# A change to a kernel

A Trainium2 kernel in raw Bass. Each change is traced through the code before it is run; then its result is given, and at the end why.

## The inputs

From the reference program:

~~~python
D_MODEL = 1024
BATCH = 1
SEQ = 512
DEPTH = 2
N_MIXERS = 2
N_SSM_LAYERS = (DEPTH + 1) // 2
N_ATTN_LAYERS = DEPTH // 2
SSM_EXPAND = 2
D_INNER = SSM_EXPAND * D_MODEL
SSM_HEAD_DIM = 64
SSM_HEADS = D_INNER // SSM_HEAD_DIM
SSM_GROUPS = 8
SSM_STATE = 128
SSM_CONV = 4
SSM_CHUNK = 128
SSM_CONV_DIM = D_INNER + 2 * SSM_GROUPS * SSM_STATE
SSM_IN_DIM = 2 * D_INNER + 2 * SSM_GROUPS * SSM_STATE + SSM_HEADS
ATTN_HEAD_DIM = 64
ATTN_HEADS = D_MODEL // (2 * ATTN_HEAD_DIM)
ATTN_V_DIM = 2 * ATTN_HEAD_DIM
Q_BLOCK = 128
D_FF = 2816
FFN_CONV = 3
RMS_EPS = 1e-6
kernel_name = "hybrid_ssd_diffattn_convffn"
_drawn_inputs = setup_inputs
def setup_inputs(seed: int = 0) -> dict:
    key = jax.random.key(seed)
    ks = jax.random.split(key, 24)
    f32 = jnp.float32
    def nrm(k, shape, scale):
        return jax.random.normal(k, shape, f32) * scale
    NS, NA = N_SSM_LAYERS, N_ATTN_LAYERS
    dt0 = jnp.exp(jax.random.uniform(ks[4], (NS, SSM_HEADS), f32, math.log(1e-3), math.log(1e-1)))
    return {
        "x": nrm(ks[0], (BATCH, SEQ, D_MODEL), 1.0),
        "ssm_w_in": nrm(ks[1], (NS, D_MODEL, SSM_IN_DIM), D_MODEL ** -0.5),
        "ssm_conv_w": nrm(ks[2], (NS, SSM_CONV, SSM_CONV_DIM), SSM_CONV ** -0.5),
        "ssm_conv_b": nrm(ks[3], (NS, SSM_CONV_DIM), 0.02),
        "ssm_dt_bias": dt0 + jnp.log(-jnp.expm1(-dt0)),
        "ssm_A_log": jnp.log(jax.random.uniform(ks[5], (NS, SSM_HEADS), f32, 1.0, 16.0)),
        "ssm_D": 1.0 + nrm(ks[6], (NS, SSM_HEADS), 0.1),
        "ssm_norm_g": 1.0 + nrm(ks[7], (NS, D_INNER), 0.1),
        "ssm_w_out": nrm(ks[8], (NS, D_INNER, D_MODEL), D_INNER ** -0.5),
        "attn_w_qkv": nrm(ks[9], (NA, D_MODEL, 3 * D_MODEL), D_MODEL ** -0.5),
        "attn_lambda_q1": nrm(ks[10], (NA, ATTN_HEAD_DIM), 0.1),
        "attn_lambda_k1": nrm(ks[11], (NA, ATTN_HEAD_DIM), 0.1),
        "attn_lambda_q2": nrm(ks[12], (NA, ATTN_HEAD_DIM), 0.1),
        "attn_lambda_k2": nrm(ks[13], (NA, ATTN_HEAD_DIM), 0.1),
        "attn_subln_g": 1.0 + nrm(ks[14], (NA, ATTN_V_DIM), 0.1),
        "attn_w_out": nrm(ks[15], (NA, D_MODEL, D_MODEL), D_MODEL ** -0.5),
        "norm_mix_pre": 1.0 + nrm(ks[16], (DEPTH, D_MODEL), 0.1),
        "norm_mix_post": 1.0 + nrm(ks[17], (DEPTH, D_MODEL), 0.1),
        "norm_ffn_pre": 1.0 + nrm(ks[18], (DEPTH, D_MODEL), 0.1),
        "norm_ffn_post": 1.0 + nrm(ks[19], (DEPTH, D_MODEL), 0.1),
        "ffn_w_up": nrm(ks[20], (DEPTH, D_MODEL, 2 * D_FF), D_MODEL ** -0.5),
        "ffn_conv_w": nrm(ks[21], (DEPTH, FFN_CONV, 2 * D_FF), FFN_CONV ** -0.5),
        "ffn_conv_b": nrm(ks[22], (DEPTH, 2 * D_FF), 0.02),
        "ffn_w_down": nrm(ks[23], (DEPTH, D_FF, D_MODEL), D_FF ** -0.5),
    }
def setup_inputs(seed=0):
    import zlib
    import numpy as np
    out = dict(_drawn_inputs(seed))
    spreads = {}
    factors = {}
    for name, (base, spread) in spreads.items():
        noise = np.random.default_rng([zlib.crc32(name.encode()), seed]).standard_normal(out[name].shape)
        drawn = base * np.exp(spread * noise) if base else spread * noise
        out[name] = __import__('jax').numpy.asarray(drawn.astype(out[name].dtype))
    for name, factor in factors.items():
        out[name] = (out[name] * factor).astype(out[name].dtype)
    return out
~~~

## The kernel

This version passes the check below. Parts that the changes do not touch are left out, as marked.

~~~python
import math
from contextlib import ExitStack, contextmanager
import numpy as np
import concourse.bass as bass
from concourse import mybir
F32 = mybir.dt.float32
F32R = mybir.dt.float32r
ALU = mybir.AluOpType
ACT = mybir.ActivationFunctionType
AX = mybir.AxisListType
P = 128
S = 512
NB = S // P
D = 1024
KC = D // P
# ... lines 16 to 38 left out
class Phase:
    def __init__(self, units, chunks, width, kind, prev):
        self.units, self.chunks, self.width, self.kind, self.prev = units, chunks, width, kind, prev
        self.U0 = prev.U0 + prev.units if prev else 0
        self.Q0 = prev.Q0 + prev.chunks if prev else 0
        self.before = {"in": 0, "out": 0}
        if prev:
            self.before = dict(prev.before)
            self.before[prev.kind] += prev.chunks
def phases():
    made, prev = [], None
    for units, chunks, width, kind in (
# ... lines 51 to 54 left out
        prev = Phase(units, chunks, width, kind, prev)
        made.append(prev)
    return made
class Chain:
    def __init__(self, sem):
        self.sem, self.n, self.dyn = sem, 0, 0
    def __call__(self, ins):
        ins.then_inc(self.sem, 1)
# ... lines 63 to 67 left out
        first = self.n
# ... lines 69 to 73 left out
def trunk(nc, x_in, w_mix, w_sout, w_up0, w_dn0, w_qkv, w_aout, w_up1, w_dn1, params, lam_in, out):
    ctx = ExitStack()
    with ctx:
        MIX, SOUT, UP0, DN0, QKV, AOUT, UP1, DN1 = PH = phases()
        dram_of = dict(zip(PH, (w_mix, w_sout, w_up0, w_dn0, w_qkv, w_aout, w_up1, w_dn1)))
        def sb(name, shape, dt=F32, scope=ctx):
            return scope.enter_context(nc.sbuf_tensor(name, shape, dt))
        def sem(name):
            return ctx.enter_context(nc.semaphore(name))
# ... lines 83 to 105 left out
        sq = sb("sq", [P, 2, S])
# ... lines 107 to 109 left out
        with ExitStack() as lap:
            mbuf = sb("mbuf", [P, KC, S], scope=lap)
# ... lines 112 to 179 left out
            at = sb("at", [P, NB, S], scope=att)
# ... lines 181 to 192 left out
        b_x = ctx.enter_context(nc.psum_tensor("b_x", [P, 2, S], F32))
        b_cb = ctx.enter_context(nc.psum_tensor("b_cb", [P, S], F32))
        b_y = ctx.enter_context(nc.psum_tensor("b_y", [P, 2, S], F32))
        scores_in = (b_x, b_y)
        b_tr, b_pv = b_cb, b_norm
        scratch = nc.dram_tensor("scratch", [2, HS, S], F32).ap()
        par_in, lam_in_s, x_in_s = sem("par_in"), sem("lam_in_s"), [sem(f"x_in{m}") for m in range(KC)]
        raw_in, first_in = [sem("raw_in0"), sem("raw_in1")], [sem(f"first_in{j}") for j in range(4)]
        own_in = sem("own_in")
        acs_out, ecs_out, acs_in, ecs_in = sem("acs_out"), sem("ecs_out"), sem("acs_in"), sem("ecs_in")
        y_sent = sem("y_sent")
        hi_made, lo_made, unit_done = sem("hi_made"), sem("lo_made"), sem("unit_done")
        evac = {"in": sem("evac_in"), "out": sem("evac_out")}
        dve_done = sem("dve_done")
        consts = sem("consts")
        sq_ready, sq_added = sem("sq_ready"), sem("sq_added")
        part_done, part_squared, part_summed = sem("part_done"), sem("part_squared"), sem("part_summed")
        pre_squared, pre_added = sem("pre_squared"), sem("pre_added")
        part_added, part_added_pool = sem("part_added"), sem("part_added_pool")
# ... lines 212 to 217 stand in the diff
        dtv_ready, dtv_back, dt_ready, dt_back = (
            sem("dtv_ready"), sem("dtv_back"), sem("dt_ready"), sem("dt_back"))
        dt_in, dt_exp, al_exp, acs_ready, ecs_ready = (
            sem("dt_in"), sem("dt_exp"), sem("al_exp"), sem("acs_ready"), sem("ecs_ready"))
        dtr_ready, tok_ready, tot_ready, dec_in, dec_exp = (
            sem("dtr_ready"), sem("tok_ready"), sem("tot_ready"), sem("dec_in"), sem("dec_exp"))
        silu_ready = sem("silu_ready")
        trb_ready, trx_ready, cb_ready, st_ready, y_ready = (
            sem("trb_ready"), sem("trx_ready"), sem("cb_ready"), sem("st_ready"), sem("y_ready"))
        btok_ready, skip_ready, col_ready, seg_ready, seg_exp = (
            sem("btok_ready"), sem("skip_ready"), sem("col_ready"), sem("seg_ready"), sem("seg_exp"))
        xw_ready, cbm_ready, prev_ready, m_ready, cs_ready = (
            sem("xw_ready"), sem("cbm_ready"), sem("prev_ready"), sem("m_ready"), sem("cs_ready"))
        y_gated, ysq_ready, ysq_added, y_normed = (
            sem("y_gated"), sem("ysq_ready"), sem("ysq_added"), sem("y_normed"))
        yhi_ready, ylo_ready = sem("yhi_ready"), sem("ylo_ready")
        table_in = sem("table_in")
        gate_ready, hb_ready, hhi_ready, hlo_ready = (
            sem("gate_ready"), sem("hb_ready"), sem("hhi_ready"), sem("hlo_ready"))
        s_ready, s_taken, mx_ready, p_ready, a_ready, tr_ready, tr_copied = (
            sem("s_ready"), sem("s_taken"), sem("mx_ready"), sem("p_ready"),
            sem("a_ready"), sem("tr_ready"), sem("tr_copied"))
        pv_ready, ob_ready, on_ready, ohi_ready, olo_ready = (
            sem("pv_ready"), sem("ob_ready"), sem("on_ready"), sem("ohi_ready"), sem("olo_ready"))
        lam_dots, lam_exps, dist_made = sem("lam_dots"), sem("lam_exps"), sem("dist_made")
# ... lines 243 to 260 left out
        def slot_of(ph, j):
            return (ph.U0 + j) % 2
        def halves_of(ph, j, first=False):
            if first and ph in WIDE and j < 4:
                own = ((ax_hi, ax_lo), (ay_hi, ay_lo)) if ph is QKV else ((fx_hi, fx_lo), (fy_hi, fy_lo))
                hi, lo = own[j // 2]
                return hi[:, j % 2, :], lo[:, j % 2, :]
            if first and (ph is MIX and j == 2 or ph is SOUT and j == 6):
                return own_hi[:], own_lo[:]
            if first and ph is AOUT and j in (2, 3):
                return ax_hi[:, j - 2, 0:ph.width], ax_lo[:, j - 2, 0:ph.width]
            slot = slot_of(ph, j)
            return w_hi[:, slot, 0:ph.width], w_lo[:, slot, 0:ph.width]
        def acc_of(ph, j):
            return bank[(ph.Q0 + j) % 2]
        def first_acc(ph, j):
            return (b_x if j >= 2 else b_y)[:, j % 2, :] if ph in WIDE else acc_of(ph, j)
        def aout_acc(j):
            return b_x[:, j - 2, :] if j in (2, 3) else acc_of(AOUT, j)
        def up_acc(ph, j, first=False):
            if first:
                return first_acc(ph, j)
            return b_x[:, j % 2, :] if j % 4 >= 2 else acc_of(ph, j)
        def raw_of(ph, j, first=False):
            if first and ph is MIX and j == 2:
                return own_raw[:]
            return first_raw[:, j, :] if first and ph in WIDE else raw[:, slot_of(ph, j), 0:ph.width]
        def raw_landed(eng, ph, j, rep):
            if ph in WIDE and isinstance(j, int) and j < 4:
                eng.wait_ge(first_in[j], 16 * (WIDE.index(ph) + 1))
# ... lines 291 to 294 left out
            slot = slot_of(ph, rep)
            apart = 2 * sum(w.U0 <= ph.U0 for w in WIDE)
            if slot == 0 and not (ph is MIX and isinstance(j, int) and j < 2):
                apart += 1
            eng.wait_ge(raw_in[slot], 8 * (ph.U0 + j) + (16 - 8 * slot) - 16 * apart)
        def load_unit(sp, ph, j, rep):
            if ph in WIDE and isinstance(j, int) and j < 4:
                sp.wait_ge(unit_done, ph.prev.U0 + 2)
# ... lines 303 to 307 left out
            slot = slot_of(ph, rep)
            if ph is MIX and isinstance(j, int) and j == 4:
                sp.wait_ge(lo_made, 1)
            elif not (isinstance(j, int) and ph.U0 + j < 2):
                sp.wait_ge(lo_made, ph.U0 + j - 1)
            sp.dma_start(raw[:, slot, 0:ph.width], dram_of[ph][j]).then_inc(raw_in[slot], 16)
        def made_at(ph, j):
            k = PH.index(ph) + 1
            if isinstance(j, int) and ph in WIDE and j < 3:
                return ph.U0 + j
            if isinstance(j, int) and j == ph.units - 1 and k < len(PH) and PH[k] in WIDE:
                return ph.U0 + j + 4
            return ph.U0 + j + 1
        def split_hi(act, ph, j, rep):
            slot, U = slot_of(ph, rep), ph.U0 + j
            first = (ph in WIDE or ph in (AOUT, MIX)) and isinstance(j, int)
            own = ph is SOUT and isinstance(j, int) and j == 6
            raw_landed(act, ph, j, rep)
            if ph is AOUT and first and j in (2, 3):
                act.wait_ge(unit_done, QKV.U0 + 4)
            elif ph is AOUT and first and j in (4, 5):
                act.wait_ge(unit_done, U - 3)
            elif first and ph in WIDE and j < 4:
                act.wait_ge(unit_done, ph.U0 - (2 if j == 3 else 3))
            elif first and ph in WIDE and j in (4, 5):
                act.wait_ge(unit_done, U - 5)
            elif ph is MIX and first and j in (3, 4):
                act.wait_ge(unit_done, 2)
            elif own:
                act.wait_ge(unit_done, MIX.U0 + 3)
            elif not (isinstance(j, int) and U < 3):
                act.wait_ge(unit_done, U - 1)
            nc.scalar.activation(halves_of(ph, j if own else rep, own or first and j < 4)[0], raw_of(ph, rep, first and j < 4),
                                 ACT.Copy).then_inc(hi_made, 1)
        def split_lo(pool, ph, j, rep):
            hi, lo = halves_of(ph, rep, ph is AOUT and isinstance(j, int))
            pool.wait_ge(hi_made, ph.U0 + j + 1)
            nc.gpsimd.tensor_tensor(lo, raw[:, slot_of(ph, rep), 0:ph.width], hi.bitcast(F32),
                                    ALU.subtract).then_inc(lo_made, 1)
        def split_lo_dve(dve, ph, j, rep=None):
            rep = j if rep is None else rep
            first = ph in (MIX, AOUT) + WIDE and isinstance(j, int) and j < 4
            hi, lo = halves_of(ph, rep, first or ph is SOUT and isinstance(j, int) and j == 6)
            dve.wait_ge(hi_made, made_at(ph, j))
            nc.vector.tensor_tensor(lo, raw_of(ph, rep, first), hi.bitcast(F32),
                                    ALU.subtract).then_inc(lo_made, 1)
        def ahead(split, eng, ph, j, rep=None):
            if isinstance(j, int) and j >= ph.units:
                k = PH.index(ph) + 1
                if k < len(PH):
                    split(eng, PH[k], j - ph.units, j - ph.units)
            else:
                split(eng, ph, j, j if rep is None else rep)
        def wait_bank(pe, ph, j):
            pv = ph.prev
            if ph in (DN0, DN1) and isinstance(j, int) and j < 2:
                pe.wait_ge(evac["in"], pv.before["in"] + pv.chunks - 3 + j)
            elif ph is QKV and isinstance(j, int) and j in (4, 5):
                pe.wait_ge(evac["out"], pv.before["out"] + pv.chunks - 5 + j)
            elif isinstance(j, int) and j < 2:
                if pv is not None:
                    pe.wait_ge(evac[pv.kind], pv.before[pv.kind] + pv.chunks - 1 + j)
            else:
                pe.wait_ge(evac[ph.kind], ph.before[ph.kind] + j - 1)
        def wait_up_bank(pe, ph, j):
            pv = ph.prev
            if isinstance(j, int) and j in (4, 5):
                pe.wait_ge(evac["out"], pv.before["out"] + pv.chunks - 5 + j)
            else:
                pe.wait_ge(evac["in"], ph.before["in"] + j - 3)
        def product(acc, slot, c, hi, lo, first, last, weights=None):
            wh, wl = weights or (w_hi[:, slot, :], w_lo[:, slot, :])
            wh, wl = wh[:, c * P:(c + 1) * P], wl[:, c * P:(c + 1) * P]
            nc.tensor.matmul(acc[:], wh, hi, start=first, stop=False)
            nc.tensor.matmul(acc[:], wh, lo, start=False, stop=False)
            return nc.tensor.matmul(acc[:], wl, hi, start=False, stop=last)
        def in_unit(pe, ph, j, rep, turn=None):
            pe.wait_ge(lo_made, ph.U0 + j + 1)
# ... lines 386 to 388 left out
            else:
                wait_bank(pe, ph, j)
                acc = acc_of(ph, rep)
            for c in range(KC):
                last = product(acc, slot_of(ph, rep), c, hn_hi[:, c, :], hn_lo[:, c, :],
# ... lines 394 to 396 left out
            last.then_inc(unit_done, 1)
# ... lines 398 to 421 left out
        def square(act, name, m, rep, src):
# ... lines 423 to 427 left out
            return nc.scalar.activation(sq[:, rep % 2, :], src, ACT.Square)
        def add_square(pool, name, m, rep):
# ... lines 430 to 435 left out
            if isinstance(m, int) and m == 0:
                nc.gpsimd.tensor_copy(ssq[:], sq[:, 0, :]).then_inc(sq_added, 1)
            else:
                nc.gpsimd.tensor_tensor(ssq[:], ssq[:], sq[:, rep % 2, :], ALU.add).then_inc(sq_added, 1)
# ... lines 440 to 442 left out
        def mix_acc(j):
            return {2: b_y[:, 0, :], 5: b_y[:, 0, :], 6: b_y[:, 1, :]}.get(j) if j in (2, 5, 6) else acc_of(MIX, j)[:]
        def first_unit(pe, j, mid={}):
            pe.wait_ge(lo_made, j + 1)
            if j in (3, 5, 7):
                pe.wait_ge(evac["in"], {3: 2, 5: 3, 7: 4}[j])
            for c in range(KC):
                last = product(mix_acc(j), slot_of(MIX, j), c, hn_hi[:, c, :], hn_lo[:, c, :], c == 0, c == KC - 1,
                               halves_of(MIX, j, True))
                if c in mid:
                    mid[c]()
# ... lines 454 to 459 stand in the diff
        def blocks(t):
            return range(t * NB // 2, (t + 1) * NB // 2)
        def hn_no(b, t, m):
            return KC * (2 * b - 1 + t if b else 0) + m + 1
# ... lines 464 to 470 stand in the diff
            pe.wait_ge(part_summed, 2 * (b - 1) + t + 1)
            for k in blocks(t):
                nc.tensor.matmul(part_norm(t)[:, k:k + 1], ssq[:, k * P:(k + 1) * P], mean_rows[:, 0, 0:1],
                                 start=k == blocks(t)[0], stop=False)
            pe.wait_ge(part_squared, 4 * (b - 1) + 2 * t + 2)
            for k in blocks(t):
                last = nc.tensor.matmul(part_norm(t)[:, k:k + 1], sq[:, 1, k * P:(k + 1) * P], mean_rows[:, 0, 0:1],
                                        start=False, stop=k == blocks(t)[-1])
            last.then_inc(stat_ready, 1)
# ... lines 480 to 485 left out
        def pair_pe(pe, ph, b, hi, lo, tiles):
            k0 = 0
            pe.wait_ge(evac["out"], ph.before["out"] + 4)
            pe.wait_ge(evac["in"], ph.before["in"])
            if ph is not AOUT:
                k0 = tiles
                for s in range(2):
                    u = ph.units - 4 + s
# ... lines 494 to 502 stand in the diff
                    u = ph.units - 2 + s
                    if t == 0:
                        pe.wait_ge(lo_made, made_at(ph, u))
                    elif ph is AOUT:
                        wait_bank(pe, ph, 2 * END + s)
# ... lines 508 to 514 stand in the diff
                        if t and s == 0 and c == 5:
                            part_bcast(pe, b, 0)
                    last.then_inc(unit_done if t else part_done, 1)
        def boundary_pe(pe, b, nxt=None):
            if nxt is None:
                part_stat(pe, b, 1)
                part_bcast(pe, b, 1)
                return
            if nxt in WIDE:
                wide_start(pe, b, nxt)
                return
            warm_up(pe)
            def chunk(j, c):
                pe.wait_ge(hnlo_ready, c + 1)
                return product(acc_of(nxt, j), slot_of(nxt, j), c, hn_hi[:, c, :], hn_lo[:, c, :],
                               c == 0, c == KC - 1)
            for j in range(2):
                pe.wait_ge(lo_made, nxt.U0 + j + 1)
                for c in range(2):
                    chunk(j, c)
            for c in range(2, KC):
                for j in range(2):
                    last = chunk(j, c)
                    if c == KC - 1:
                        last.then_inc(unit_done, 1)
            pe.wait_ge(sq_added, KC - 1)
            norm_stat(ssq, 0)
            first_unit(pe, 2, {1: lambda: root_turn(pe, norm_no["pre0"]), 3: lambda: norm_bcast(pe, norm_no["pre0"])})
        def wide_start(pe, b, nxt):
            def chunk(t, j, c):
                pe.wait_ge(hnlo_ready, hn_no(b, t, c))
# ... lines 546 to 556 stand in the diff
                for j in range(4):
                    chunk(1, j, c)
            for n, j in enumerate((2, 3, 0, 1)):
                for c in (KC - 2, KC - 1):
                    last = chunk(1, j, c)
                last.then_inc(unit_done, 1)
                if n == 1:
                    pe.wait_ge(pre_added, 2 * (KC - 1) * b)
                    norm_stat(ssq, 0)
# ... lines 566 to 568 left out
        def boundary_act(act, b, nxt=None):
            if b == 0:
                for m in range(KC):
                    act.wait_ge(x_in_s[m], 16)
                    nc.scalar.activation(hn_hi[:, m, :], x[:, m, :], ACT.Copy,
                                         scale=gain(*GAINS[b][1], m)).then_inc(hnhi_ready, 1)
                    nc.scalar.activation(sq_all[:, m, :], x[:, m, :], ACT.Square).then_inc(sq_ready, 1)
                    if m == 1:
                        split_hi(act, nxt, 1, 1)
                split_hi(act, nxt, 2, 2)
                split_hi(act, nxt, 3, 3)
                norm_root(act, norm_no["pre0"])
                act.wait_ge(bc_ready, norm_no["pre0"] + 1)
                nc.scalar.activation(r_pre[:], b_norm[:], ACT.Copy).then_inc(rpre_copied, 1)
                split_hi(act, nxt, 4, 4)
                return
            ph = PH[2 * b - 1]
            def take(t, s):
                if t:
                    act.wait_ge(unit_done, ph.U0 + ph.units - 1 + s)
# ... lines 589 to 594 stand in the diff
                    ins.then_inc(evac["out"], 1)
            def part_root(t):
                act.wait_ge(stat_ready, norm_no[f"post{b}"] + t + 1)
                cells = slice(blocks(t)[0], blocks(t)[-1] + 1)
                nc.scalar.activation(root[:, cells], part_norm(t)[:, cells], ACT.Sqrt,
                                     bias=eps[:]).then_inc(root_ready, 1)
            def chunk(t, m):
                act.wait_ge(x_new, x_no(b, t, m))
                nc.scalar.activation(hn_hi[:, m, tokens(t)], x[:, m, tokens(t)], ACT.Copy,
                                     scale=gain(*GAINS[b][1], m)).then_inc(hnhi_ready, 1)
                if m < 2:
                    act.wait_ge(stat_ready, norm_no[f"post{b}"] + t + 1)
                else:
                    act.wait_ge(pre_added, (KC - 1) * (2 * (b - 1) + t) + max(m - 2, 1))
                nc.scalar.activation(sq[:, m % 2, tokens(t)], x[:, m, tokens(t)], ACT.Square).then_inc(pre_squared, 1)
# ... lines 610 to 615 stand in the diff
                part_root(1)
                return
            chunk(0, 0)
            chunk(0, 1)
            take(1, 1)
            chunk(0, 2)
            part_root(1)
            for m in range(3, KC):
                chunk(0, m)
            split_hi(act, nxt, 4, 4)
            for m in range(KC):
                chunk(1, m)
            norm_root(act, norm_no[f"pre{b}"])
            act.wait_ge(bc_ready, norm_no[f"pre{b}"] + 1)
            nc.scalar.activation(r_pre[:], b_norm[:], ACT.Copy).then_inc(rpre_copied, 1)
        def boundary_pool(pool, b, nxt=None):
            if b:
                pool.wait_ge(sq_added, added0[f"post{b}"] + KC - 2)
                for t in range(2):
                    pool.wait_ge(part_squared, 4 * (b - 1) + 2 * t + 1)
                    nc.gpsimd.tensor_tensor(ssq[:, tokens(t)], ssq[:, tokens(t)], sq[:, 0, tokens(t)],
                                            ALU.add).then_inc(part_summed, 1)
            if nxt is not None:
                pool.wait_ge(lo_made, nxt.U0 + (5 if nxt in WIDE else 3))
                return
            for m in PARTS_POOL:
                pool.wait_ge(scaled, PARTS_POOL.index(m) + 1)
                nc.gpsimd.tensor_tensor(x[:, m, tokens(1)], x[:, m, tokens(1)], mbuf[:, m, tokens(1)],
                                        ALU.add).then_inc(part_added_pool, 1)
        def part_diag(dve, b, t):
            n = norm_no[f"post{b}"]
            dve.wait_ge(root_ready, n + t + 1)
            if t == 0:
                dve.wait_ge(rcol_ready, n)
# ... lines 650 to 655 stand in the diff
                    dve.wait_ge(hnhi_ready, m + 1)
                    nc.vector.scalar_tensor_tensor(hn_lo[:, m, :], x[:, m, :], gain(*GAINS[b][1], m),
                                                   hn_hi[:, m, :].bitcast(F32), ALU.mult, ALU.subtract
                                                   ).then_inc(hnlo_ready, 1)
                    if m == 1:
                        split_lo_dve(dve, nxt, 1)
                    if m:
                        dve.wait_ge(sq_ready, m + 1)
                        if m > 1:
                            dve.wait_ge(sq_added, m - 1)
                        nc.vector.tensor_tensor(ssq[:], sq_all[:, 0, :] if m == 1 else ssq[:], sq_all[:, m, :],
                                                ALU.add).then_inc(sq_added, 1)
                split_lo_dve(dve, nxt, 2)
                norm_col(dve, "pre0")
                split_lo_dve(dve, nxt, 3)
                dve.wait_ge(rpre_copied, b + 1)
                return
            def lo(t, m):
                dve.wait_ge(hnhi_ready, hn_no(b, t, m))
                nc.vector.scalar_tensor_tensor(hn_lo[:, m, tokens(t)], x[:, m, tokens(t)], gain(*GAINS[b][1], m),
                                               hn_hi[:, m, tokens(t)].bitcast(F32), ALU.mult, ALU.subtract
                                               ).then_inc(hnlo_ready, 1)
            def new_x(t, m):
                ch(nc.vector.scalar_tensor_tensor(mbuf[:, m, tokens(t)], mbuf[:, m, tokens(t)], gain(*GAINS[b][0], m),
                                                  part_norm(t)[:, tokens(t)], ALU.mult, ALU.mult))
                dve.wait_ge(dve_done, ch.value())
                nc.vector.tensor_tensor(x[:, m, tokens(t)], x[:, m, tokens(t)], mbuf[:, m, tokens(t)],
                                        ALU.add).then_inc(x_new, 1)
            def sum_square(t, m):
                dve.wait_ge(pre_squared, KC * (2 * (b - 1) + t) + m + 1)
                if m > 1:
                    dve.wait_ge(pre_added, (KC - 1) * (2 * (b - 1) + t) + m - 1)
                nc.vector.tensor_tensor(ssq[:, tokens(t)], sq[:, 0, tokens(t)] if m == 1 else ssq[:, tokens(t)],
                                        sq[:, m % 2, tokens(t)], ALU.add).then_inc(pre_added, 1)
            part_diag(dve, b, 0)
            if nxt is None:
                end_dve(dve, b)
                return
            for t in range(2):
# ... lines 695 to 706 stand in the diff
            norm_col(dve, f"pre{b}")
            dve.wait_ge(rpre_copied, b + 1)
        def end_dve(dve, b):
            for t in range(2):
                if t:
                    part_diag(dve, b, t)
                dve.wait_ge(bc_ready, norm_no[f"post{b}"] + t + 1)
                made = {}
                def part_of(m):
                    return b_y[:, m // 4, tokens(m // 2 % 2)] if t and m not in PARTS_POOL else mbuf[:, m, tokens(t)]
                def scale(m):
                    ins = nc.vector.scalar_tensor_tensor(part_of(m), mbuf[:, m, tokens(t)], gain(*GAINS[b][0], m),
                                                         part_norm(t)[:, tokens(t)], ALU.mult, ALU.mult)
                    if t and m in PARTS_POOL:
                        ins.then_inc(scaled, 1)
                    else:
                        ch(ins)
                        made[m] = ch.value()
                def add(m):
# ... lines 726 to 732 stand in the diff
                        if not (t and m in PARTS_POOL):
                            add(m)
        def out_halves_pe(pe, ph, i, hi, lo, tiles, ready=None, mid=None):
            for q in range(4):
                half, s = divmod(q, 2)
                pe.wait_ge(lo_made, ph.U0 + 4 * i + q + 1)
                if half == 0:
                    wait_bank(pe, ph, 2 * i + s)
                for c in range(tiles):
                    k = half * tiles + c
                    if ready is not None and s == 0:
                        ready(k)
                    last = product(acc_of(ph, s), slot_of(ph, q), c, hi[:, k, :], lo[:, k, :],
                                   k == 0, k == 2 * tiles - 1)
                last.then_inc(unit_done, 1)
                if mid is not None:
                    mid(q)
        def sout_acc(m):
            return (acc_of(SOUT, 0), acc_of(SOUT, 1), b_cb, b_x[:, 0, :])[m]
        def sout_start(pe):
            def part(u, ks):
                m = u % 4
                for k in ks:
                    pe.wait_ge(ylo_ready, Y_ORDER.index(k) + 1)
                    last = product(sout_acc(m), slot_of(SOUT, u), k % KC, y_hi[:, k, :], y_lo[:, k, :],
                                   k == Y_ORDER[0], k == YC - 1, halves_of(SOUT, u, True))
                return last
            def begin(u):
                pe.wait_ge(lo_made, SOUT.U0 + u + 1)
# ... lines 762 to 764 left out
            part(0, first).then_inc(unit_done, 1)
# ... lines 766 to 768 left out
            part(1, first).then_inc(unit_done, 1)
            begin(2)
            pe.wait_ge(cbm_ready, NG)
            part(2, first).then_inc(unit_done, 1)
# ... lines 773 to 775 left out
            part(3, first).then_inc(unit_done, 1)
# ... lines 777 to 787 left out
            part(4, end).then_inc(unit_done, 1)
            part(5, end).then_inc(unit_done, 1)
            for u in (6, 7):
                begin(u)
                part(u, range(KC, YC)).then_inc(unit_done, 1)
        def out_chunk_act(act, ph, m, rep, b, units_before):
            act.wait_ge(unit_done, ph.U0 + units_before)
            if ph is SOUT and isinstance(m, int) and m < 4:
                acc = sout_acc(m)
            elif ph is AOUT and isinstance(m, int) and m < 4:
                acc = aout_acc(m)
            else:
                acc = acc_of(ph, rep)
            square(act, f"post{b}", m, rep, acc[:]).then_inc(sq_ready, 1)
            nc.scalar.activation(mbuf[:, m, :], acc[:], ACT.Copy).then_inc(evac["out"], 1)
        def out_halves(eng, ph, i, split, chunk):
# ... lines 804 to 807 left out
            chunk(2 * i, 0, 4 * i + 3)
            ahead(split, eng, ph, 4 * i + 5, 5)
            chunk(2 * i + 1, 1, 4 * i + 4)
        def first_units(split, eng, ph, js):
            k = PH.index(ph) + 1
            if k < len(PH):
                for j in js:
                    split(eng, PH[k], j, j)
        def out_phase(eng, ph, split, chunk):
            if ph is AOUT:
                ahead(split, eng, AOUT, 4, 4)
                chunk(0, 0, 1)
                ahead(split, eng, AOUT, 5, 5)
                for m in range(1, 4):
                    chunk(m, m % 2, m + 1)
                ahead(split, eng, AOUT, 6, 6)
                chunk(4, 0, 5)
                first_units(split, eng, ph, range(3))
                ahead(split, eng, AOUT, 7, 7)
                chunk(5, 1, 6)
                first_units(split, eng, ph, (3,))
                return
            if ph is SOUT:
                for m in range(4):
                    if m:
                        ahead(split, eng, SOUT, 6 + m, m % 2)
                    chunk(m, m % 2, 5 + m)
                out_halves(eng, ph, 2, split, chunk)
            else:
                out_halves(eng, ph, 0, split, chunk)
                with eng.Fori(1, END) as i:
                    out_halves(eng, ph, i, split, chunk)
            ahead(split, eng, ph, ph.units - 2, 2)
            first_units(split, eng, ph, range(3))
            ahead(split, eng, ph, ph.units - 1, 3)
            first_units(split, eng, ph, (3,))
        def out_phase_act(act, ph, b, nxt=None):
# ... lines 845 to 847 left out
            boundary_act(act, b, nxt)
        def out_phase_pool(pool, ph, b, nxt=None):
# ... lines 850 to 852 left out
            boundary_pool(pool, b, nxt)
        def out_phase_dve(dve, ph, b, nxt=None, first=2):
            dve.wait_ge(lo_made, ph.U0 + first)
            if first % 2:
                split_lo_dve(dve, ph, first)
            with dve.Fori((first + 1) // 2, ph.units // 2 - 1) as i:
                split_lo_dve(dve, ph, 2 * i, 0)
                split_lo_dve(dve, ph, 2 * i + 1, 1)
            split_lo_dve(dve, ph, ph.units - 2)
            first_units(split_lo_dve, dve, ph, range(3))
            split_lo_dve(dve, ph, ph.units - 1)
            first_units(split_lo_dve, dve, ph, (3,))
            boundary_dve(dve, b, nxt)
        def take_unit(dve, ph, j, rep, ug, taps, n_conv, first=False):
            dve.wait_ge(unit_done, ph.U0 + j + (3 if first and j < 2 else 1))
# ... lines 868 to 871 left out
            else:
                acc = up_acc(ph, rep, first) if ph in (UP0, UP1) else acc_of(ph, rep)[:]
            nc.vector.tensor_tensor(ug[:, taps - 1:taps - 1 + S], acc[:], r_pre[:],
                                    ALU.mult).then_inc(evac["in"], 1)
        def conv(dve, ph, j, rep, ug, taps, wcol, dst, n_conv, mid=None, first=False, taken=False):
            if not taken:
                take_unit(dve, ph, j, rep, ug, taps, n_conv, first)
            dve.wait_ge(evac["in"], ph.before["in"] + j + 1)
            ch(nc.vector.tensor_scalar(dst, ug[:, taps - 1:taps - 1 + S], col(wcol + taps - 1), col(wcol + taps),
                                       ALU.mult, ALU.add))
            if mid is not None:
                mid()
            for t in range(taps - 1):
                dve.wait_ge(dve_done, ch.value())
                ins = nc.vector.scalar_tensor_tensor(dst, ug[:, t:t + S], col(wcol + t), dst, ALU.mult, ALU.add)
# ... lines 887 to 904 left out
        def states_pe(pe, g):
            pe.wait_ge(xw_ready, g)
            pe.wait_ge(btok_ready, g)
            for c in range(NB - 1):
                last = nc.tensor.matmul(b_x[:, c // 2, (c % 2) * 2 * P:(c % 2) * 2 * P + 2 * P], btok[:, c, :],
                                        xdd[:, c, :, :].rearrange("p h d -> p (h d)"), start=True, stop=True)
            last.then_inc(st_ready, 1)
        def turn_pe(pe, g, first=False, norm=None):
# ... lines 913 to 930 left out
            if first:
                pe.wait_ge(evac["in"], 6)
# ... lines 933 to 975 left out
        def segments(act, g, first=False, heads=range(HG)):
# ... lines 977 to 986 left out
        def squares_act(act, g):
            for jj in range(2):
                act.wait_ge(y_gated, 2 * g - 1 + jj)
                nc.scalar.activation(yt[:, jj, :], y_at(2 * g - 2 + jj), ACT.Square).then_inc(ysq_ready, 1)
        def take_btok(act, g, first=False):
# ... lines 992 to 994 left out
            nc.scalar.activation(btok[:].rearrange("p c n -> p (c n)"), b_y[:, 0, :], ACT.Copy).then_inc(btok_ready, 1)
        def mix_act(act, g, first=False, last=False):
# ... lines 997 to 1057 left out
            for jj in range(2):
                act.wait_ge(evac["in"], 6 * g + 6 + jj)
# ... lines 1060 to 1064 left out
        def add_y_squares(pool, g):
            pool.wait_ge(ysq_ready, 2 * g)
            nc.gpsimd.tensor_tensor(yt[:, 0, :], yt[:, 0, :], yt[:, 1, :], ALU.add).then_inc(ysq_added, 1)
# ... lines 1068 to 1076 left out
        def mix_conv(dve, g, c, first):
            def mid():
                if c == 3:
                    dve.wait_ge(ysq_ready, 2 * g)
                    nc.vector.tensor_tensor(yt[:, 0, :], yt[:, 0, :], yt[:, 1, :], ALU.add).then_inc(ysq_added, 1)
# ... lines 1082 to 1105 left out
        def dt_dve(dve):
# ... lines 1107 to 1124 left out
            nc.vector.scalar_tensor_tensor(dt_tok[:].rearrange("p c h -> p (c h)"), t_p[:], 2.0, t_v[:],
                                           ALU.mult, ALU.add).then_inc(dt_ready, 1)
# ... lines 1127 to 1156 left out
        def mix_dve(dve, g, first=False, last=False):
# ... lines 1158 to 1191 left out
            dve.wait_ge(unit_done, 6 * g + 6)
            nc.vector.tensor_tensor(zs[:, 0, :], mix_acc(5) if first else acc_of(MIX, 5)[:], r_pre[:], ALU.mult).then_inc(evac["in"], 1)
            if first:
                dve.wait_ge(tot_ready, 1)
                nc.vector.tensor_tensor(wdec[:].rearrange("p c h -> p (c h)"), b_cb[:, 0:NB * HS],
                                        nacs[:].rearrange("p c h -> p (c h)"), ALU.add).then_inc(dec_in, 1)
            if last:
                y_split_dve(dve, range(4))
            dve.wait_ge(unit_done, 6 * g + 7)
            nc.vector.tensor_tensor(zs[:, 1, :], mix_acc(6) if first else acc_of(MIX, 6)[:], r_pre[:], ALU.mult).then_inc(evac["in"], 1)
# ... lines 1202 to 1233 left out
        def y_split_act(act, ks):
            for k in ks:
                nc.scalar.activation(y_hi[:, k, :], y_at(k), ACT.Copy).then_inc(yhi_ready, 1)
        def y_split_dve(dve, ks):
            for k in ks:
                dve.wait_ge(yhi_ready, Y_ORDER.index(k) + 1)
# ... lines 1240 to 1253 left out
        def ffn_act(act, up, layer):
            def hidden_hi(m):
                act.wait_ge(hb_ready, layer * FC + m + 1)
                nc.scalar.activation(h_hi[:, m, :], hb[:], ACT.Copy).then_inc(hhi_ready, 1)
# ... lines 1258 to 1276 left out
        def ffn_pool(pool, dn):
            pool.wait_ge(lo_made, dn.U0 + 2)
        def ffn_dve(dve, up, layer):
# ... lines 1280 to 1284 left out
            def pair(m, rep, gate=None, up_half=None, first=False):
                def lo(j, r):
# ... lines 1287 to 1319 left out
        def aout_step(pe, j, c):
            if c == 0:
                pe.wait_ge(lo_made, AOUT.U0 + j + 1)
                if j < 2:
                    wait_bank(pe, AOUT, j)
# ... lines 1325 to 1329 left out
            if c == KC - 1:
                last.then_inc(unit_done, 1)
        def att_pe(pe, h, b):
# ... lines 1333 to 1371 left out
            if one:
                pe.wait_ge(evac["in"], QKV.before["in"] + 3 * h + (1 if starting else 0))
# ... lines 1374 to 1414 left out
        def att_act(act, h, b):
# ... lines 1416 to 1429 left out
            def copy_back(i, name, a):
# ... lines 1431 to 1433 left out
                nc.scalar.activation(aT[:, 0:i + 1, i * P:(i + 1) * P],
                                     b_tr[:, 0:(i + 1) * P].rearrange("p (j q) -> p j q", j=i + 1),
                                     ACT.Copy).then_inc(tr_copied, 1)
# ... lines 1437 to 1454 left out
            if one:
                act.wait_ge(tr_ready, use(h, "v") + 1)
                nc.scalar.activation(vtok[:, b1, :, :].rearrange("p c e -> p (c e)"), b_tr[:],
                                     ACT.Copy).then_inc(tr_copied, 1)
            if two:
                act.wait_ge(pv_ready, h - 1)
                nc.scalar.activation(ob[:], b_pv[:], ACT.Copy)
                nc.scalar.activation(osq[:], b_pv[:], ACT.Square).then_inc(ob_ready, 1)
# ... lines 1463 to 1471 left out
            if two:
                act.wait_ge(on_ready, h - 1)
                nc.scalar.activation(o_hi[:, h - 2, :], on[:], ACT.Copy).then_inc(ohi_ready, 1)
        def att_dve(dve, h, b):
# ... lines 1476 to 1479 left out
            def take(j, dst):
                u = 3 * h + j
                first = isinstance(u, int) and u < 4
                dve.wait_ge(unit_done, QKV.U0 + u + (3 if first and u < 2 else 1))
# ... lines 1484 to 1489 left out
                ins.then_inc(evac["in"], 1)
            def biased(i):
# ... lines 1492 to 1495 left out
                nc.vector.scalar_tensor_tensor(
                    sc[:, sl, :, 0:keys], dist[:, S - keys:S].unsqueeze(1).to_broadcast([P, 2, keys]),
                    slopes[:, bass.ds(h - 1, 1)], scores_in[sl][:, :, 0:keys], ALU.mult, ALU.add).then_inc(s_taken, 1)
# ... lines 1499 to 1501 left out
            def combine(i):
# ... lines 1503 to 1513 left out
                nc.vector.scalar_tensor_tensor(at[:, i, 0:keys], pr[:, sl, 1, 0:keys], cf[:, sl, 1:2],
                                               at[:, i, 0:keys], ALU.mult, ALU.add).then_inc(a_ready, 1)
# ... lines 1516 to 1553 left out
            if isinstance(h, int) and h == NH - 1:
                dve.wait_ge(lo_made, AOUT.U0 + 1)
# ... lines 1556 to 1575 left out
        def _(sp):
# ... lines 1577 to 1618 left out
            for m in range(KC):
                sp.wait_ge(part_added, m + 1)
                sp.dma_start(out[:, m, tokens(0)], x[:, m, tokens(0)]).then_inc(y_sent, 16)
            for m in (0, 2, 1, 4, 3, 5, 6, 7):
                if m in PARTS_POOL:
                    sp.wait_ge(part_added_pool, PARTS_POOL.index(m) + 1)
                else:
                    sp.wait_ge(part_added, KC + (1, 3, 7).index(m) + 1)
                sp.dma_start(out[:, m, tokens(1)], x[:, m, tokens(1)]).then_inc(y_sent, 16)
# ... lines 1628 to 1709 left out
        def _(dve):
# ... lines 1711 to 1715 left out
            dve.wait_ge(unit_done, 1)
            nc.vector.tensor_tensor(d_v[:], bank[0][0:HS, :], r_pre[0:HS, :], ALU.mult).then_inc(evac["in"], 1)
            dve.wait_ge(evac["in"], 1)
            nc.vector.tensor_scalar(d_v[:], d_v[:], par[0:HS, DTB:DTB + 1], None, ALU.add).then_inc(dtv_ready, 1)
# ... lines 1720 to 1742 left out
            nc.vector.tensor_reduce(lam_s[:, 0:2], lam_p[:].rearrange("p (a d) -> p a d", a=2), AX.X,
                                    ALU.add).then_inc(lam_dots, 1)
# ... lines 1745 to 1751 left out
        def _(pe):
# ... lines 1753 to 1767 left out
            for j in (4, 5):
                pe.wait_ge(lo_made, AOUT.U0 + j + 1)
                pe.wait_ge(evac["out"], AOUT.before["out"] + j - 3)
# ... lines 1771 to 1773 left out
                last.then_inc(unit_done, 1)
# ... lines 1775 to 1785 left out
def _halves_of_four(w):
    k = w.shape[0] // 2
    tiles = {(m, h): _tiles(w, m * P, h * k, (h + 1) * k) for m in range(KC) for h in range(2)}
# ... lines 1789 to 1855 left out
~~~

## The check

Each version is built for the chip and then run in the instruction-level simulator with its race detector on. The run must end, and the outputs must be finite and agree with the reference within bounds. A version can fail by a data race, a semaphore race, a deadlock, NaN or inf, wrong values, a read of memory that it has not written, or a refusal by the build. The simulator fills memory that was never written with NaN and refuses most reads of bytes that still belong to an earlier tile. The race detector takes semaphore waits and drains, with what follows from them, as order. Queue order serves between TensorE's matmuls and transposes, except in the row-tile case below; on another engine it does not order a compute instruction's write after an earlier compute instruction's read, whatever the distance. It also counts as data races, when nothing orders them, two engines on one PSUM bank and 32-partition quadrant, reads included; two matmuls from different row tiles of one tiling mode into one bank and quadrant; and two Pool instructions in which different Q7 cores both read or both write the same 16 partitions, the cores being counted from each operand's start partition. A wait on an engine's compute instruction covers its earlier compute instructions. Most reads of SBUF or PSUM bytes last written under another tensor's name are refused, padding included.

## Change 1, to the kernel above

~~~diff
--- before.py
+++ after.py
@@ -212,6 +212,7 @@
         stat_ready, root_ready, root_turned, rcol_ready, bc_ready = (
             sem("stat_ready"), sem("root_ready"), sem("root_turned"), sem("rcol_ready"), sem("bc_ready"))
         rpre_copied = sem("rpre_copied")
+        kept = sem("kept")
         scaled, x_new = sem("scaled"), sem("x_new")
         hnhi_ready, hnlo_ready = sem("hnhi_ready"), sem("hnlo_ready")
         conv_ready = sem("conv_ready")
@@ -454,6 +455,7 @@
             last.then_inc(unit_done, 1)
         GAINS = {0: (None, (0, 0)), 1: ((0, 1), (0, 2)), 2: ((0, 3), (1, 0)), 3: ((1, 1), (1, 2)), 4: ((1, 3), None)}
         END = KC // 2 - 1
+        KEEPS = (1, 2, 4)
         PARTS_POOL = (0, 2, 4, 5, 6)
         def tokens(t):
             return slice(t * S // 2, (t + 1) * S // 2)
@@ -464,7 +466,8 @@
         def x_no(b, t, m):
             return KC * (2 * (b - 1) + t) + m + 1
         def part_acc(ph, t, s):
-            return acc_of(ph, s)[:, tokens(1)] if t else b_x[:, s, tokens(0)]
+            own = t if ph is AOUT else not t
+            return acc_of(ph, s)[:, tokens(t)] if own else b_x[:, s, tokens(t)]
         def part_norm(t):
             return b_cb if t else b_norm
         def part_stat(pe, b, t):
@@ -494,9 +497,7 @@
                     pe.wait_ge(lo_made, made_at(ph, u))
                     wait_bank(pe, ph, 2 * END + s)
                     for c in range(tiles):
-                        for t in range(2):
-                            last = product(part_acc(ph, t, s), slot_of(ph, u), c, hi[:, c, tokens(t)],
-                                           lo[:, c, tokens(t)], c == 0, False)
+                        last = product(acc_of(ph, s), slot_of(ph, u), c, hi[:, c, :], lo[:, c, :], c == 0, False)
                     last.then_inc(unit_done, 1)
             for t in range(2):
                 for s in range(2):
@@ -508,7 +509,7 @@
                     for c in range(tiles):
                         k = k0 + c
                         last = product(part_acc(ph, t, s), slot_of(ph, u), c, hi[:, k, tokens(t)], lo[:, k, tokens(t)],
-                                       k == 0, c == tiles - 1)
+                                       c == 0 and (t == 1 or ph is AOUT), c == tiles - 1)
                         if t and s == 0 and c == 2:
                             pe.wait_ge(rpre_copied, b)
                             part_stat(pe, b, 0)
@@ -546,11 +547,17 @@
                 return product(first_acc(nxt, j)[:, tokens(t)], 0, c, hn_hi[:, c, tokens(t)], hn_lo[:, c, tokens(t)],
                                t == 0 and c == 0, t == 1 and c == KC - 1, halves_of(nxt, j, True))
             pe.wait_ge(lo_made, nxt.U0 + 4)
-            for c in range(KC):
+            for c in range(2):
+                for j in range(2):
+                    chunk(0, j, c)
+            part_stat(pe, b, 1)
+            pe.wait_ge(evac["out"], nxt.before["out"])
+            for c in range(2):
+                for j in (2, 3):
+                    chunk(0, j, c)
+            for c in range(2, KC):
                 for j in range(4):
                     chunk(0, j, c)
-                if c == 0:
-                    part_stat(pe, b, 1)
                 if c == 5:
                     part_bcast(pe, b, 1)
             for c in range(KC - 2):
@@ -589,6 +596,11 @@
                 else:
                     act.wait_ge(part_done, 2 * (b - 1) + s + 1)
                     act.wait_ge(sq_added, added0[f"post{b}"] + KC - 3 + s)
+                if t and ph is not AOUT:
+                    act.wait_ge(evac["out"], ph.before["out"] + KC - 1 + s)
+                    nc.scalar.activation(sq[:, s, tokens(t)], mbuf[:, 2 * END + s, tokens(t)],
+                                         ACT.Square).then_inc(part_squared, 1)
+                    return
                 nc.scalar.activation(sq[:, s, tokens(t)], part_acc(ph, t, s), ACT.Square).then_inc(part_squared, 1)
                 ins = nc.scalar.activation(mbuf[:, 2 * END + s, tokens(t)], part_acc(ph, t, s), ACT.Copy)
                 if t:
@@ -610,6 +622,10 @@
             take(0, 0)
             take(0, 1)
             part_root(0)
+            if ph is not AOUT:
+                for s in range(2):
+                    nc.scalar.activation(mbuf[:, 2 * END + s, tokens(1)], acc_of(ph, s)[:, tokens(1)],
+                                         ACT.Copy).then_inc(kept, 1)
             take(1, 0)
             if nxt is None:
                 take(1, 1)
@@ -650,6 +666,14 @@
                 dve.wait_ge(bc_ready, n)
             cells = slice(blocks(t)[0], blocks(t)[-1] + 1)
             nc.vector.reciprocal(rcol[:, cells], root[:, cells]).then_inc(rcol_ready, 1)
+        def join(dve, b, s):
+            ph = PH[2 * b - 1]
+            if ph is AOUT:
+                return
+            dve.wait_ge(unit_done, ph.U0 + ph.units - 1 + s)
+            dve.wait_ge(kept, 2 * KEEPS.index(b) + s + 1)
+            nc.vector.tensor_tensor(mbuf[:, 2 * END + s, tokens(1)], mbuf[:, 2 * END + s, tokens(1)],
+                                    b_x[:, s, tokens(1)], ALU.add).then_inc(evac["out"], 1)
         def boundary_dve(dve, b, nxt=None):
             if b == 0:
                 for m in range(KC):
@@ -695,12 +719,16 @@
                 dve.wait_ge(bc_ready, norm_no[f"post{b}"] + t + 1)
                 new_x(t, 0)
                 new_x(t, 1)
+                if t == 0:
+                    join(dve, b, 0)
                 for m in range(KC):
                     lo(t, m)
                     if m:
                         sum_square(t, m)
                     if m + 2 < KC:
                         new_x(t, m + 2)
+                    if t == 0 and m == 1:
+                        join(dve, b, 1)
                     if t == 0 and m == 4:
                         part_diag(dve, b, 1)
             split_lo_dve(dve, nxt, 4)
@@ -726,7 +754,10 @@
                     dve.wait_ge(dve_done, made[m])
                     nc.vector.tensor_tensor(x[:, m, tokens(t)], x[:, m, tokens(t)], part_of(m),
                                             ALU.add).then_inc(part_added, 1)
-                for steps in (((0, 1), (2, 3), (4, 5), (6, 7)) if t == 0 else ((0, 2, 1), (4, 3), (5, 6, 7))):
+                for n, steps in enumerate(((0, 1), (2, 3), (4, 5), (6, 7)) if t == 0 else
+                                          ((0, 2, 1), (4, 3), (5, 6, 7))):
+                    if t == 0 and n in (1, 3):
+                        join(dve, b, n // 2)
                     for m in steps:
                         scale(m)
                     for m in steps:
~~~

### Trace

1. The diff in order.
   - New semaphore `kept`; new tuple `KEEPS = (1, 2, 4)`.
   - `part_acc`: for AOUT, t=0 is `b_x[:, s, tokens(0)]` and t=1 is `acc_of` tokens(1), as before. For SOUT, DN0 and DN1, t=0 is now `acc_of` tokens(0) and t=1 is `b_x[:, s, tokens(1)]`.
   - `pair_pe`: the first-K-half units write `acc_of(ph, s)` at full width. The start flag of the second half changes.
   - `wide_start`: units 0 and 1 (b_y) run c=0,1, then `part_stat(1)`, a wait on `evac["out"]`, then units 2 and 3 (b_x), then c=2..7.
   - `take(1, s)` for non-AOUT squares `mbuf` after an `evac["out"]` wait and copies nothing.
   - `boundary_act`: two copies of acc tokens(1) into `mbuf` chunks 6 and 7, incrementing `kept`.
   - `join` on VectorE adds `b_x` tokens(1) into `mbuf` and increments `evac["out"]`. It is called from `boundary_dve` and `end_dve`.

2. Is the sum complete? Take DN0, s=0. The first half writes acc columns 0..511 with start on c=0. The second half at t=0 passes `c == 0 and (t == 1 or ph is AOUT)` = False, so it adds to columns 0..255, whose written bits are set. At t=1, c=0 starts a fresh group in b_x bank 0, columns 256..511. Acc columns 256..511 hold half one and b_x holds half two; `join` adds them. For AOUT `k0` is 0, so c==0 equals the old `k == 0`. The values are right.

3. Does start=True in b_x clear bits that are still needed? It clears bank s only. Under the new mapping a non-AOUT phase has no t=0 data in b_x, and each s has its own bank. AOUT uses b_x for t=0 only. Nothing is lost.

4. Is reading acc tokens(1) legal when its own columns never see a stop? The bank's group is closed by `c == tiles - 1` at t=0. The Trainium skill's PSUM page lets a synchronised read of a partial sum happen in the middle of a group. The kernel's `wide_start` likewise starts on tokens(0) and stops on tokens(1) of one bank.

5. Is acc free for the full-width write? `wait_bank(ph, 6 + s)` waits for `evac["out"]` before+5 and before+6, so chunks 4 and 5 are copied out. b_x at t=1 stands behind the waits at the top of `pair_pe`: out before+4 (which covers SOUT's chunk 3 in b_x) and `evac["in"]` at `ph.before["in"]`.

6. Do the `kept` copies race with TensorE? ACT has passed `part_done` for s=1 in `take(0, 1)`, and matmuls complete in order, so both banks are final. TensorE then writes b_x, and later b_y, b_norm and b_cb. The next writers of the acc banks, units 4 and 5 of the next phase, wait for out +7 and +8. Those counts come from `join`, which waits on `kept`. Closed.

7. Bank conflicts around `join`. `join(0)` waits for `unit_done` at U0+units-1, that is t=1, s=0. The first-half units bring the count to U0+units-2, so the number fits. It reads b_x bank 0 while TensorE may write bank 1 for s=1. `join(1)` waits one more. The next TensorE write to b_x is unit 2 or 3 in `wide_start`, behind `pe.wait_ge(evac["out"], nxt.before["out"])`, which needs all 8 increments. The b_y units in between touch other banks.

8. Counting `evac["out"]`. Chunks 0..5 give 6 from ACT; the joins give 7 and 8. `take(1, s)` waits for KC-1+s = 7, 8. Could a join stand in for an ACT increment in an earlier wait? The join needs the last units, and TensorE reached those after `wait_bank` saw 6. The next out phase's ACT increments follow ACT's own wait for 8. No wait can be met by a different increment. The old increment in `take` is skipped by `return`, so there is no double count.

9. Counting `kept`: two per b in 1, 2, 4. The waits are 1,2 / 3,4 / 5,6 by `2 * KEEPS.index(b) + s + 1`. AOUT (b=3) returns before `index`, and the ACT side has the same guard.

10. Deadlock for b=1, 2.
    - ACT runs take(0,0), take(0,1), root(0), kept twice, then waits for 7.
    - TensorE at t=1, s=0 does stat(0) at c=2 and bcast(0) at c=5. These need `part_squared`, `part_summed`, the root and `part_diag(0)`, all before ACT's new wait.
    - VectorE gets `bc_ready`, does new_x(0,0), new_x(0,1) and join(0). ACT goes on through take(1,0), chunk(0,0), chunk(0,1), then waits for 8.
    - VectorE runs lo(0,0), new_x 2, lo(0,1), sum_square(0,1) (`pre_squared` 2, from chunks 0 and 1), new_x 3, join(1). No step needs chunk(0,2). ACT is released.
    - TensorE needs `hnlo_ready` 2 for units 0 and 1, then `part_squared` 4(b-1)+4 from take(1,1). Both arrive.
    - ACT's chunk(0,2) waits for `pre_added` 1, already given. root(1) gets its stat, and `part_diag(1)` at m=4 gets its root. bcast(1) after c=5 needs lo(0,5), which follows m=4. No cycle.

11. Deadlock for b=3: take(1,1) on ACT still increments to 8 after chunk(0,1), which needs only x_new 2. The new TensorE wait is met. For b=4: `end_dve` at t=0 calls join at n=1 (s=0) and n=3 (s=1). Neither waits on anything after ACT's takes, and `t == 0` keeps n at 0..3. `part_diag(1)` follows both.

12. Same-engine read-after-write on `mbuf` chunks 6 and 7, tokens(1). new_x(1, 6), or scale in `end_dve`, reads what `join` wrote. It stands behind `bc_ready` for t=1, which follows part_stat(1), which waits for the squares ACT made after `evac["out"]` 7 and 8. That chain orders both join's write before the read and ACT's read before the in-place scaling. The join itself reads ACT's copy after `kept`.

13. Is the earlier write into `mbuf` tokens(1) safe against the previous boundary? Its last readers there under the name `mbuf` are new_x and the x additions, whose `x_new` ACT awaited in chunk(1, m), and the copies also stand behind `part_done`. For b=1 no earlier boundary reads `mbuf`.

14. `sq[:, s, tokens(1)]`: its old reader is covered by take(0, s)'s `sq_added` waits. chunk(1, 0) overwrites it only after the second stat. `part_squared` still gains four per boundary, so the Pool waits fit.

15. Legality: `join` has one PSUM input and one SBUF input, fp32, with output in SBUF, on VectorE. The full-width product has 512 columns, one bank. One more semaphore is small against the 256 on the core, of which some are reserved. The widths 256 and 256 match.

16. Moving part_stat(1) behind c=1 still writes b_cb. VectorE at t=0 reads b_norm and `join` reads b_x. No new conflict arises.

17. No fault was found. The riskiest access is VectorE's read of b_x in `join` against the next phase's matmuls into b_x, closed by `pe.wait_ge(evac["out"], nxt.before["out"])`. The in-place sum in `mbuf` is closed by the chain of step 12. The forecast is a pass.

Verdict before the run: it passes the check (chance of passing: 90 in 100).

### Result

The version passed the check.

## Why change 1 passed

A near version was refused by the build:

~~~text
AssertionError: tensor_tensor: in0 and in1 cannot both be in PSUM; an instruction reads at most one non-scalar input from PSUM (copy one to SBUF first)
  line 1763, in _: out_phase_dve(dve, SOUT, 1, UP0, first=7)
  line 890, in out_phase_dve: boundary_dve(dve, b, nxt)
  line 717, in boundary_dve: join(dve, b, 0)
  line 669, in join: nc.vector.tensor_tensor(mbuf[:, 2 * END + s, tokens(1)], acc_of(ph, s)[:, tokens(1)],
~~~

From that version to this one:

~~~diff
--- before.py
+++ after.py
@@ -213,4 +213,5 @@
             sem("stat_ready"), sem("root_ready"), sem("root_turned"), sem("rcol_ready"), sem("bc_ready"))
         rpre_copied = sem("rpre_copied")
+        kept = sem("kept")
         scaled, x_new = sem("scaled"), sem("x_new")
         hnhi_ready, hnlo_ready = sem("hnhi_ready"), sem("hnlo_ready")
@@ -455,4 +456,5 @@
         GAINS = {0: (None, (0, 0)), 1: ((0, 1), (0, 2)), 2: ((0, 3), (1, 0)), 3: ((1, 1), (1, 2)), 4: ((1, 3), None)}
         END = KC // 2 - 1
+        KEEPS = (1, 2, 4)
         PARTS_POOL = (0, 2, 4, 5, 6)
         def tokens(t):
@@ -621,4 +623,8 @@
             take(0, 1)
             part_root(0)
+            if ph is not AOUT:
+                for s in range(2):
+                    nc.scalar.activation(mbuf[:, 2 * END + s, tokens(1)], acc_of(ph, s)[:, tokens(1)],
+                                         ACT.Copy).then_inc(kept, 1)
             take(1, 0)
             if nxt is None:
@@ -666,6 +672,6 @@
                 return
             dve.wait_ge(unit_done, ph.U0 + ph.units - 1 + s)
-            dve.wait_ge(evac["out"], ph.before["out"] + 2 * END + s)
-            nc.vector.tensor_tensor(mbuf[:, 2 * END + s, tokens(1)], acc_of(ph, s)[:, tokens(1)],
+            dve.wait_ge(kept, 2 * KEEPS.index(b) + s + 1)
+            nc.vector.tensor_tensor(mbuf[:, 2 * END + s, tokens(1)], mbuf[:, 2 * END + s, tokens(1)],
                                     b_x[:, s, tokens(1)], ALU.add).then_inc(evac["out"], 1)
         def boundary_dve(dve, b, nxt=None):
@@ -722,5 +728,5 @@
                     if m + 2 < KC:
                         new_x(t, m + 2)
-                    if t == 0 and m == 2:
+                    if t == 0 and m == 1:
                         join(dve, b, 1)
                     if t == 0 and m == 4:
~~~

The riskiest line is the new sum in `join`, because both halves of the product end in PSUM: half one in `acc_of(ph, s)[:, tokens(1)]`, half two in `b_x[:, s, tokens(1)]`. The near version gave both to one VectorE `tensor_tensor`, and the build refused it at `join(dve, b, 0)`: "in0 and in1 cannot both be in PSUM". That rule comes from the message. The Trainium skill's PSUM page agrees and says that the chip would read the second input as zeros without an error.

Here ScalarE first copies half one into `mbuf` and increments `kept`. `join` waits for `kept` at 1,2 / 3,4 / 5,6 for b = 1, 2, 4 and adds only `b_x` from PSUM.

The second `join` now sits at `m == 1`. At `m == 2` it would follow `lo(0, 2)`, which needs ScalarE's `chunk(0, 2)`. That chunk stands behind `take(1, 1)`, which waits for the eighth `evac["out"]`, the one `join(1)` gives. The printed code shows that cycle; it was not run, since the build stopped first.

PSUM order holds as well: TensorE writes `b_x` for the next phase only after `pe.wait_ge(evac["out"], nxt.before["out"])`, so after both joins.

The trace in hindsight. The forecast was right. Step 15 decided it: `join` has "one PSUM input and one SBUF input", exactly what the near version lacked. Step 10 closed the other real risk by running VectorE through m = 1 and placing `join(1)` before anything that needs `chunk(0, 2)`. Recounted: `wait_bank` gives before+5 and +6, the joins give 7 and 8, and units 4 and 5 of the next phase wait for +7 and +8. The pass settles for the checker the read of step 4. Step 17 names the `b_x` read as the riskiest access, and its closing line holds.

To carry over. When a matmul's sum is split over two PSUM banks and joined on VectorE, check that only one tensor input is in PSUM. Then check that the join is issued before any VectorE step whose ScalarE producer stands behind a wait for that join.
